# A change to a kernel

A Trainium2 kernel in Tile for eight cores. Each change is traced through the code before it is run; then its result is given, and at the end why.

## The inputs

From the reference program:

~~~python
D_MODEL = 1024
BATCH = 1
SEQ = 1024
DEPTH = 1
A_W = D_MODEL // 2
CONV_A = 31
B_W = D_MODEL // 2
CONV_B = 3
C_HEADS = 8
C_HEAD_DIM = 64
C_W = C_HEADS * C_HEAD_DIM
Q_BLOCK = 128
M_HEADS = 4
M_HEAD_DIM = 64
M_W = M_HEADS * M_HEAD_DIM
MEM_LEN = 256
N_BRANCH = 4
ALPHA = (2.0 * DEPTH) ** 0.25
BETA = (8.0 * DEPTH) ** -0.25
LN_EPS = 1e-5
SPLITS = (
    2 * A_W, A_W,
    B_W, B_W, B_W, B_W,
    C_W, C_W, C_W, C_HEADS, C_W,
    M_W, M_W,
    N_BRANCH * D_MODEL,
)
IN_COLS = sum(SPLITS)
SPLIT_CUTS = tuple(int(c) for c in np.cumsum(SPLITS)[:-1])
kernel_name = 'hybrid_gated_conformer_shortconv_fox_memxattn'
_drawn_inputs = setup_float32
def setup_float32(seed: int = 0) -> dict:
    key = jax.random.key(0)
    ks = jax.random.split(key, 20)
    f32 = jnp.float32
    nrm = lambda k, shape, scale: jax.random.normal(k, shape, f32) * scale
    return {
        'x': nrm(ks[0], (BATCH, SEQ, D_MODEL), 1.0),
        'mem': nrm(ks[1], (BATCH, MEM_LEN, D_MODEL), 1.0),
        'w_in': nrm(ks[2], (DEPTH, D_MODEL, IN_COLS), D_MODEL ** -0.5),
        'b_forget': jax.random.uniform(ks[3], (DEPTH, C_HEADS), f32, 1.0, 5.0),
        'conv_a_w': nrm(ks[4], (DEPTH, CONV_A, A_W), CONV_A ** -0.5),
        'conv_a_b': nrm(ks[5], (DEPTH, A_W), 0.02),
        'ln_a_g': 1.0 + nrm(ks[6], (DEPTH, A_W), 0.05),
        'ln_a_b': nrm(ks[7], (DEPTH, A_W), 0.02),
        'conv_b_w': nrm(ks[8], (DEPTH, CONV_B, B_W), CONV_B ** -0.5),
        'w_kv_mem': nrm(ks[9], (DEPTH, D_MODEL, 2 * M_W), D_MODEL ** -0.5),
        'mem_ln_g': 1.0 + nrm(ks[10], (D_MODEL,), 0.05),
        'mem_ln_b': nrm(ks[11], (D_MODEL,), 0.02),
        'p_a': nrm(ks[12], (DEPTH, A_W, D_MODEL), BETA * A_W ** -0.5),
        'p_b': nrm(ks[13], (DEPTH, B_W, D_MODEL), BETA * B_W ** -0.5),
        'p_c': nrm(ks[14], (DEPTH, C_W, D_MODEL), BETA * C_W ** -0.5),
        'p_m': nrm(ks[15], (DEPTH, M_W, D_MODEL), BETA * M_W ** -0.5),
        'w_out': nrm(ks[16], (DEPTH, D_MODEL, D_MODEL), BETA * D_MODEL ** -0.5),
        'ln_g': 1.0 + nrm(ks[17], (DEPTH, D_MODEL), 0.05),
        'ln_b': nrm(ks[18], (DEPTH, D_MODEL), 0.02),
    }
def setup_float32(seed=0):
    import zlib
    import numpy as np
    out = dict(_drawn_inputs(seed))
    spreads = {}
    factors = {'mem': 5.878,
     'b_forget': 188.16,
     'conv_a_b': 64.0,
     'ln_a_g': 200.0,
     'ln_a_b': 200.0,
     'w_kv_mem': 5.636,
     'mem_ln_g': 8.0,
     'mem_ln_b': 22.44,
     'p_m': 5.514,
     'ln_b': 2.909,
     'conv_a_w': 2.865,
     'conv_b_w': 8.0,
     'p_b': 8.0,
     'p_c': 64.0}
    for name, (base, spread) in spreads.items():
        noise = np.random.default_rng([zlib.crc32(name.encode()), seed]).standard_normal(out[name].shape)
        drawn = base * np.exp(spread * noise) if base else spread * noise
        out[name] = __import__('jax').numpy.asarray(drawn.astype(out[name].dtype))
    for name, factor in factors.items():
        out[name] = (out[name] * factor).astype(out[name].dtype)
    return out
def setup_inputs():
    return {k: jnp.asarray(v).astype(jnp.bfloat16) for k, v in setup_float32(0).items()}
~~~

## The kernel

This version passes the check below.

~~~python
import concourse.bass as bass
from concourse import mybir
BF = mybir.dt.bfloat16
F32 = mybir.dt.float32
ALU = mybir.AluOpType
ACT = mybir.ActivationFunctionType
AX = mybir.AxisListType
ds = bass.ds
GROUPS = [list(range(8))]
ALPHA = 2.0 ** 0.25
EPS = 1e-5
O_AU, O_AV, O_AG = 0, 512, 1024
O_BH, O_BB, O_BC, O_BG = 1536, 2048, 2560, 3072
O_Q, O_K, O_V, O_F, O_CG = 3584, 4096, 4608, 5120, 5128
O_MQ, O_MG, O_G = 5640, 5896, 6152
def input_shard_spec():
    return {}
def kernel(tc, ins, outs):
    nc = tc.nc
    x = ins["x"][0]
    mem = ins["mem"][0]
    w_in = ins["w_in"][0].rearrange("(k p) c -> p k c", p=128)
    out = outs[0][0]
    pid = nc.partition_id()
    c64 = pid * 64
    cp = tc.sbuf_pool(name="const", bufs=1)
    rp = tc.sbuf_pool(name="roll", bufs=2)
    p1 = tc.psum_pool(name="p1", bufs=4)
    p2 = tc.psum_pool(name="p2", bufs=2)
    bp = tc.sbuf_pool(name="big", bufs=9)
    PE_SP = {mybir.EngineType.PE, mybir.EngineType.SP}
    with cp as cp, rp as rp, p1 as p1, p2 as p2, bp as bp, tc.manual_schedule(engines=PE_SP):
        T = lambda shape, dt, name: cp.tile(shape, dt, name=name)
        def big(shape):
            return bp.tile(shape, BF, name="wbig")
        def ps1(dt=F32):
            return p1.tile([128, 512 if dt == F32 else 1024], dt, name="bank")
        def ps2():
            return p2.tile([128, 1024], F32, name="bank2")
        xr = []
        def load_x(lo, hi, srcap):
            for i in range(lo, hi):
                t = rp.tile([128, 1024], BF, name="xr", bufs=8)
                nc.sync.dma_start(out=t[:], in_=srcap[i * 128:(i + 1) * 128, :])
                xr.append(t)
        def wpair(name, o1, o2):
            t = T([128, 8, 128], BF, name)
            nc.sync.dma_start(out=t[:, :, 0:64], in_=w_in[:, :, ds(c64 + o1, 64)])
            nc.sync.dma_start(out=t[:, :, 64:128], in_=w_in[:, :, ds(c64 + o2, 64)])
            return t
        bfg = T([128, 1], BF, "bfg")
        nc.gpsimd.dma_start(
            out=bfg[:], in_=ins["b_forget"][:, ds(pid, 1)].to_broadcast([128, 1])
        )
        rawa = T([32, 128], BF, "rawa")
        rawb = T([4, 128], BF, "rawb")
        nc.vector.memset(rawa[:], 0.0)
        nc.vector.memset(rawb[:], 0.0)
        nc.gpsimd.dma_start(out=rawa[1:32, 0:64], in_=ins["conv_a_w"][0][:, ds(c64, 64)])
        nc.gpsimd.dma_start(out=rawa[0:31, 64:128], in_=ins["conv_a_w"][0][:, ds(c64, 64)])
        nc.gpsimd.dma_start(out=rawb[1:4, 0:64], in_=ins["conv_b_w"][0][:, ds(c64, 64)])
        nc.gpsimd.dma_start(out=rawb[0:3, 64:128], in_=ins["conv_b_w"][0][:, ds(c64, 64)])
        cab16 = T([128, 1], BF, "cab16")
        for h in range(2):
            nc.gpsimd.dma_start(
                out=cab16[64 * h:64 * h + 64, :],
                in_=ins["conv_a_b"][0, ds(c64, 64)].rearrange("(c o) -> c o", o=1),
            )
        lag16 = T([128, 4], BF, "lag16")
        lab16 = T([128, 4], BF, "lab16")
        nc.gpsimd.dma_start(out=lag16[:], in_=ins["ln_a_g"][0].rearrange("(p k) -> p k", k=4))
        nc.gpsimd.dma_start(out=lab16[:], in_=ins["ln_a_b"][0].rearrange("(p k) -> p k", k=4))
        load_x(0, 4, x)
        w_qk = wpair("w_qk", O_Q, O_K)
        load_x(4, 8, x)
        w_vf = T([128, 8, 65], BF, "w_vf")
        nc.sync.dma_start(out=w_vf[:, :, 0:64], in_=w_in[:, :, ds(c64 + O_V, 64)])
        nc.sync.dma_start(out=w_vf[:, :, 64:65], in_=w_in[:, :, ds(pid + O_F, 1)])
        w_a = wpair("w_a", O_AU, O_AV)
        w_cg = wpair("w_cg", O_CG, O_AG)
        w_b1 = wpair("w_b1", O_BC, O_BB)
        w_b2 = wpair("w_b2", O_BH, O_BG)
        xo = T([128, 1024], BF, "xo")
        nc.sync.dma_start(out=xo[:], in_=x[ds(pid * 128, 128), :])
        load_x(0, 2, mem)
        memr = xr[8:]
        w_kv = big([128, 8, 512])
        nc.sync.dma_start(out=w_kv[:], in_=ins["w_kv_mem"][0].rearrange("(k p) c -> p k c", p=128))
        mgb = T([128, 1024], BF, "mgb")
        mbb = T([128, 1024], BF, "mbb")
        nc.sync.dma_start(out=mgb[:], in_=ins["mem_ln_g"][:].unsqueeze(0).to_broadcast([128, 1024]))
        nc.sync.dma_start(out=mbb[:], in_=ins["mem_ln_b"][:].unsqueeze(0).to_broadcast([128, 1024]))
        w_m = big([128, 8, 512])
        nc.sync.dma_start(out=w_m[:], in_=w_in[:, :, O_MQ:O_MQ + 512])
        w_g = []
        for n in (3, 1, 0, 2):
            for h in range(2):
                t = big([128, 8, 512])
                o = O_G + n * 1024 + h * 512
                nc.sync.dma_start(out=t[:], in_=w_in[:, :, o:o + 512])
                w_g.append((n, h, t))
        pw = {}
        for nm, kt in (("p_m", 2), ("p_b", 4), ("p_a", 4), ("p_c", 4)):
            pw[nm] = big([128, kt, 1024])
            pat = "(k p) d -> p k d" if nm == "p_m" else "(p k) d -> p k d"
            nc.sync.dma_start(out=pw[nm][:], in_=ins[nm][0].rearrange(pat, k=kt))
        w_o = [big([128, 4, 1024]) for _ in range(2)]
        for h in range(2):
            nc.sync.dma_start(
                out=w_o[h][:],
                in_=ins["w_out"][0].rearrange("(k p) d -> p k d", p=128)[:, 4 * h:4 * h + 4, :],
            )
        lng = T([128, 1024], BF, "w_qk")
        lnb = T([128, 1024], BF, "w_a")
        nc.sync.dma_start(out=lng[:], in_=ins["ln_g"][0:1, :].to_broadcast([128, 1024]))
        nc.sync.dma_start(out=lnb[:], in_=ins["ln_b"][0:1, :].to_broadcast([128, 1024]))
        ident = T([128, 128], BF, "ident")
        nc.gpsimd.memset(ident[:], 0.0)
        nc.gpsimd.affine_select(out=ident[:], in_=ident[:], compare_op=ALU.not_equal, fill=1.0,
                                base=0, pattern=[[-1, 128]], channel_multiplier=1)
        maskn = T([128, 128], BF, "maskn")
        nc.gpsimd.memset(maskn[:], 0.0)
        nc.gpsimd.affine_select(out=maskn[:], in_=maskn[:], compare_op=ALU.is_ge, fill=-1e30,
                                base=0, pattern=[[-1, 128]], channel_multiplier=1)
        triu = T([128, 128], F32, "triu")
        nc.gpsimd.memset(triu[:], 0.0)
        nc.gpsimd.affine_select(out=triu[:], in_=triu[:], compare_op=ALU.is_gt, fill=1.0,
                                base=0, pattern=[[-1, 128]], channel_multiplier=1)
        onesf = T([128, 128], F32, "onesf")
        nc.gpsimd.memset(onesf[:], 1.0)
        nhalf = T([128, 1], F32, "nhalf")
        nc.gpsimd.memset(nhalf[:], -0.5)
        onesb = T([128, 128], BF, "onesb")
        nc.gpsimd.memset(onesb[:], 1.0)
        rev32 = T([32, 32], BF, "rev32")
        nc.gpsimd.memset(rev32[:], 0.0)
        nc.gpsimd.affine_select(out=rev32[:], in_=rev32[:], compare_op=ALU.not_equal, fill=1.0,
                                base=-31, pattern=[[1, 32]], channel_multiplier=1)
        rev4 = T([4, 4], BF, "rev4")
        nc.gpsimd.memset(rev4[:], 0.0)
        nc.gpsimd.affine_select(out=rev4[:], in_=rev4[:], compare_op=ALU.not_equal, fill=1.0,
                                base=-3, pattern=[[1, 4]], channel_multiplier=1)
        e64 = T([128, 64], BF, "e64")
        nc.vector.tensor_tensor(out=e64[:], in0=ident[:, 0:64], in1=ident[:, 64:128], op=ALU.add)
        cab = T([128, 1], F32, "cab")
        nc.vector.tensor_copy(out=cab[:], in_=cab16[:])
        bff = T([128, 1], F32, "bff")
        nc.vector.tensor_copy(out=bff[:], in_=bfg[:])
        lag = T([128, 4], F32, "lag")
        nc.vector.tensor_scalar(out=lag[:], in0=lag16[:], scalar1=0.5, scalar2=None, op0=ALU.mult)
        lab = T([128, 4], F32, "lab")
        nc.vector.tensor_scalar(out=lab[:], in0=lab16[:], scalar1=0.5, scalar2=None, op0=ALU.mult)
        flip = [0]
        def evac(out_, in_):
            flip[0] ^= 1
            if flip[0]:
                nc.vector.tensor_copy(out=out_, in_=in_)
            else:
                nc.scalar.copy(out=out_, in_=in_)
        def transpose8(dst, src):
            pt = ps1(BF)
            for k in range(8):
                nc.tensor.transpose(pt[:, k * 128:(k + 1) * 128], src[:, k * 128:(k + 1) * 128], ident[:])
            evac(dst, pt[:].rearrange("p (k r) -> p k r", k=8))
        def proj(w, h):
            ps = ps1()
            for k in range(8):
                nc.tensor.matmul(ps[:], lhsT=w[:, k, :], rhs=xT[:, k, h * 512:(h + 1) * 512],
                                 start=(k == 0), stop=(k == 7))
            return ps
        xT = T([128, 8, 1024], BF, "xT")
        qa = T([67, 1024], BF, "qa")
        ka = T([67, 1024], BF, "ka")
        nc.vector.memset(qa[64:67, :], 1.0)
        for h in range(2):
            for i in range(4 * h, 4 * h + 4):
                transpose8(xT[:, :, i * 128:(i + 1) * 128], xr[i])
            ps = proj(w_qk, h)
            sl = slice(h * 512, (h + 1) * 512)
            nc.scalar.mul(out=qa[0:64, sl], in_=ps[0:64, :], mul=0.125)
            nc.vector.tensor_copy(out=ka[0:64, sl], in_=ps[64:128, :])
        v = T([128, 8, 64], BF, "v")
        ft = T([128, 8], F32, "ft")
        for g in range(2):
            ps = ps1()
            for i4 in range(4):
                i = g * 4 + i4
                for k in range(8):
                    nc.tensor.matmul(ps[:, i4 * 65:i4 * 65 + 65], lhsT=xT[:, k, i * 128:(i + 1) * 128],
                                     rhs=w_vf[:, k, :], start=(k == 0), stop=(k == 7))
            pv = ps[:, 0:260].rearrange("p (i c) -> p i c", c=65)
            nc.vector.tensor_copy(out=v[:, g * 4:g * 4 + 4, :], in_=pv[:, :, 0:64])
            nc.vector.tensor_scalar(out=ft[:, g * 4:g * 4 + 4], in0=pv[:, :, 64], scalar1=bff[:],
                                    scalar2=None, op0=ALU.add)
        na = T([128, 8], F32, "na")
        nc.vector.scalar_tensor_tensor(out=na[:], in0=ft[:], scalar=-1.0, in1=ft[:], op0=ALU.mult, op1=ALU.min)
        ef = T([128, 8], F32, "ef")
        nc.scalar.activation(out=ef[:], in_=na[:], func=ACT.Exp)
        l1 = T([128, 8], F32, "l1")
        nc.scalar.activation(out=l1[:], in_=ef[:], func=ACT.Ln, bias=1.0)
        lf = T([128, 8], F32, "lf")
        nc.vector.scalar_tensor_tensor(out=lf[:], in0=ft[:], scalar=0.0, in1=l1[:], op0=ALU.min, op1=ALU.subtract)
        ex = T([128, 9], F32, "ex")
        nc.vector.memset(ex[:, 0:1], 0.0)
        nc.vector.tensor_tensor_scan(out=ex[:, 1:9], data0=onesf[:, 0:8], data1=lf[:], initial=0.0,
                                     op0=ALU.mult, op1=ALU.add)
        def conv_weights(raw, rev, nl, scale, name):
            ps = ps1()
            nc.tensor.matmul(ps[:, 0:nl], lhsT=raw[:], rhs=rev[:], start=True, stop=True)
            val = T([128, nl], BF, name + "v")
            nc.scalar.mul(out=val[:], in_=ps[:, 0:nl], mul=scale)
            wt = T([128, nl, 64], BF, name)
            nc.vector.tensor_tensor(
                out=wt[:],
                in0=val[:].unsqueeze(2).to_broadcast([128, nl, 64]),
                in1=e64[:].unsqueeze(1).to_broadcast([128, nl, 64]),
                op=ALU.mult,
            )
            return wt
        wca = conv_weights(rawa, rev32, 32, 0.5, "wca")
        wcb = conv_weights(rawb, rev4, 4, 1.0, "wcb")
        ha = T([128, 16 + 512], BF, "ha")
        nc.vector.memset(ha[:, 0:16], 0.0)
        def f_a(h):
            ps = proj(w_a, h)
            sg = rp.tile([64, 512], BF, name="sg")
            nc.scalar.activation(out=sg[:], in_=ps[64:128, :], func=ACT.Tanh, scale=0.5)
            for ph in range(2):
                nc.vector.scalar_tensor_tensor(
                    out=ha[64 * ph:64 * ph + 64, 16 + h * 256:16 + h * 256 + 256],
                    in0=sg[:].rearrange("p (t f) -> p t f", f=2)[:, :, ph],
                    scalar=1.0,
                    in1=ps[0:64, :].rearrange("p (t f) -> p t f", f=2)[:, :, ph],
                    op0=ALU.add, op1=ALU.mult)
        send_a = T([64, 8, 2, 128], BF, "send_a")
        send_b = T([64, 8, 2, 128], BF, "send_b")
        gc = T([64, 1024], BF, "gc")
        def f_cg(h):
            ps = proj(w_cg, h)
            th = rp.tile([128, 512], BF, name="th")
            nc.scalar.activation(out=th[:], in_=ps[:], func=ACT.Tanh, scale=0.5)
            nc.vector.scalar_tensor_tensor(out=gc[:, h * 512:(h + 1) * 512], in0=th[0:64, :], scalar=1.0,
                                           in1=ps[0:64, :], op0=ALU.add, op1=ALU.mult)
            nc.vector.scalar_tensor_tensor(
                out=send_a[:, h * 4:h * 4 + 4, 1, :],
                in0=th[64:128, :].rearrange("p (s r) -> p s r", r=128), scalar=1.0,
                in1=ps[64:128, :].rearrange("p (s r) -> p s r", r=128), op0=ALU.add, op1=ALU.mult)
        cva = {}
        def f_conva(part):
            if part == 0:
                cva["ps"] = ps1()
            psa = cva["ps"]
            for s in range(8 * part, 8 * part + 8):
                nc.tensor.matmul(psa[:], lhsT=wca[:, 2 * s:2 * s + 2, :].rearrange("p f c -> p (f c)"),
                                 rhs=ha[:, 16 - s:16 - s + 512], start=(s == 0), stop=(s == 15))
            if part == 1:
                for ph in range(2):
                    nc.scalar.activation(
                        out=send_a[:, :, 0, :].rearrange("p s (t f) -> p s t f", f=2)[:, :, :, ph],
                        in_=psa[64 * ph:64 * ph + 64, :].rearrange("p (s t) -> p s t", s=8),
                        func=ACT.Identity, bias=cab[64 * ph:64 * ph + 64, :])
        recv_a = T([128, 4, 256], BF, "recv_a")
        recv_b = T([128, 4, 256], BF, "recv_b")
        def exchange(recv, send, stream):
            with tc.collective(replica_groups=GROUPS, shared_outs=[recv[:]], sems=1, stream=stream) as cc:
                inc = cc.remote_dma_broadcast_einops(
                    recv[:], send[:].rearrange("p s t r -> p (s t r)"), remote_sem=cc.sems[0],
                    rearrange="R (c k) (S f) -> S (R c) k f", sizes={"k": 4})
                cc.wait_inc(cc.sems[0], inc, acquire=[recv[:]])
        hb = T([128, 16 + 512], BF, "hb")
        gb = T([128, 512], BF, "gb")
        nc.vector.memset(hb[:, 0:16], 0.0)
        bst = {}
        def f_b1(h):
            pA = proj(w_b1, h)
            bcb = rp.tile([128, 512], BF, name="bcb")
            nc.scalar.copy(out=bcb[:], in_=pA[:])
            bst[h] = bcb
        def f_b2(h):
            bcb = bst[h]
            pB = proj(w_b2, h)
            th = rp.tile([128, 512], BF, name="thb")
            nc.scalar.activation(out=th[64:128, :], in_=pB[64:128, :], func=ACT.Tanh, scale=0.5)
            g2 = rp.tile([128, 512], BF, name="g2b")
            nc.vector.scalar_tensor_tensor(out=g2[64:128, :], in0=th[64:128, :], scalar=1.0, in1=pB[64:128, :],
                                           op0=ALU.add, op1=ALU.mult)
            for ph in range(2):
                v2 = lambda a: a.rearrange("p (t f) -> p t f", f=2)[:, :, ph]
                nc.vector.tensor_tensor(out=hb[64 * ph:64 * ph + 64, 16 + h * 256:16 + h * 256 + 256],
                                        in0=v2(bcb[0:64, :]), in1=v2(pB[0:64, :]), op=ALU.mult)
                nc.gpsimd.tensor_tensor(out=gb[64 * ph:64 * ph + 64, h * 256:h * 256 + 256],
                                        in0=v2(bcb[64:128, :]), in1=v2(g2[64:128, :]), op=ALU.mult)
        def f_convb():
            psb = ps1()
            for s in range(2):
                nc.tensor.matmul(psb[:], lhsT=wcb[:, 2 * s:2 * s + 2, :].rearrange("p f c -> p (f c)"),
                                 rhs=hb[:, 16 - s:16 - s + 512], start=(s == 0), stop=(s == 1))
            for ph in range(2):
                nc.vector.tensor_tensor(
                    out=send_b[:, :, 0, :].rearrange("p s (t f) -> p s t f", f=2)[:, :, :, ph],
                    in0=psb[64 * ph:64 * ph + 64, :].rearrange("p (s t) -> p s t", s=8),
                    in1=gb[64 * ph:64 * ph + 64, :].rearrange("p (s t) -> p s t", s=8), op=ALU.mult)
        xTo = T([128, 8, 128], BF, "xTo")
        f_a(0)
        pc = ps1()
        nc.tensor.matmul(pc[:, 0:8], lhsT=triu[:], rhs=lf[:], start=True, stop=False)
        nc.tensor.matmul(pc[:, 0:8], lhsT=onesf[:], rhs=ex[:, 0:8], start=False, stop=True)
        hml = T([128, 8, 3], BF, "hml")
        r1 = T([128, 8], F32, "r1")
        r2 = T([128, 8], F32, "r2")
        nc.vector.tensor_scalar(out=r1[:], in0=pc[:, 0:8], scalar1=-1.0, scalar2=None, op0=ALU.mult)
        nc.vector.tensor_copy(out=hml[:, :, 0], in_=r1[:])
        nc.vector.tensor_tensor(out=r2[:], in0=r1[:], in1=hml[:, :, 0], op=ALU.subtract)
        nc.vector.tensor_copy(out=hml[:, :, 1], in_=r2[:])
        nc.vector.tensor_tensor(out=r1[:], in0=r2[:], in1=hml[:, :, 1], op=ALU.subtract)
        nc.vector.tensor_copy(out=hml[:, :, 2], in_=r1[:])
        f_a(1)
        pr = ps2()
        for j in range(8):
            nc.tensor.matmul(pr[0:3, j * 128:(j + 1) * 128], lhsT=hml[:, j, :], rhs=ident[:], start=True, stop=True)
        nc.vector.tensor_copy(out=ka[64:67, :], in_=pr[0:3, :])
        transpose8(xTo[:], xo)
        def layer_norm_stats(src, mv):
            st = rp.tile([128, 2, 6], F32, name="bnst")
            for h in range(2):
                nc.vector.bn_stats(out=st[:, h, :], in_=src[:, h * 512:(h + 1) * 512])
            nc.vector.bn_aggr(out=mv[:], in_=st[:])
            nc.vector.tensor_scalar(out=mv[:, 1:2], in0=mv[:, 1:2], scalar1=EPS, scalar2=None, op0=ALU.add)
            nc.gpsimd.tensor_tensor(out=mv[:, 1:2], in0=mv[:, 1:2], in1=nhalf[:], op=ALU.pow)
        mnT = T([128, 8, 256], BF, "mnT")
        mns = []
        def mem_ln(t):
            mv = rp.tile([128, 2], F32, name="mv")
            layer_norm_stats(memr[t], mv)
            mf = rp.tile([128, 1024], F32, name="mf", bufs=1)
            mn = rp.tile([128, 1024], BF, name="mn", bufs=2)
            nc.vector.tensor_scalar(out=mf[:], in0=memr[t][:], scalar1=mv[:, 0:1], scalar2=mv[:, 1:2],
                                    op0=ALU.subtract, op1=ALU.mult)
            nc.gpsimd.tensor_tensor(out=mf[:], in0=mf[:], in1=mgb[:], op=ALU.mult)
            nc.gpsimd.tensor_tensor(out=mn[:], in0=mf[:], in1=mbb[:], op=ALU.add)
            mns.append(mn)
        mkT = T([128, 2, 256], F32, "mkT")
        mvv = T([128, 2, 256], BF, "mvv")
        def f_mnt():
            for t in range(2):
                transpose8(mnT[:, :, t * 128:(t + 1) * 128], mns[t])
        def f_mk(j):
            ps = ps1()
            for k in range(8):
                nc.tensor.matmul(ps[:, 0:256], lhsT=w_kv[:, k, j * 128:(j + 1) * 128], rhs=mnT[:, k, :],
                                 start=(k == 0), stop=(k == 7))
            nc.scalar.copy(out=mkT[:, j, :], in_=ps[:, 0:256])
        def f_mv(t):
            ps = ps1()
            for k in range(8):
                nc.tensor.matmul(ps[:, 0:256], lhsT=mnT[:, k, t * 128:(t + 1) * 128], rhs=w_kv[:, k, 256:512],
                                 start=(k == 0), stop=(k == 7))
            nc.scalar.copy(out=mvv[:, t, :], in_=ps[:, 0:256])
        mq = T([128, 2, 128], F32, "mq")
        mgt = T([128, 2, 128], BF, "mgt")
        def f_mq(j):
            ps = ps1()
            for k in range(8):
                nc.tensor.matmul(ps[:, 0:128], lhsT=w_m[:, k, j * 128:(j + 1) * 128], rhs=xTo[:, k, :],
                                 start=(k == 0), stop=(k == 7))
            if j < 2:
                nc.scalar.mul(out=mq[:, j, :], in_=ps[:, 0:128], mul=0.125)
            else:
                th = rp.tile([128, 128], BF, name="thm")
                nc.scalar.activation(out=th[:], in_=ps[:, 0:128], func=ACT.Tanh, scale=0.5)
                nc.vector.scalar_tensor_tensor(out=mgt[:, j - 2, :], in0=th[:], scalar=1.0, in1=ps[:, 0:128],
                                               op0=ALU.add, op1=ALU.mult)
        oN = T([128, 8, 64], BF, "oN")
        S, PB, PT = {}, {}, {}
        def att_s(i):
            n = (i + 1) * 128
            ps = ps2()
            for c0 in range(0, n, 512):
                c1 = min(n, c0 + 512)
                nc.tensor.matmul(ps[:, c0:c1], lhsT=qa[:, i * 128:(i + 1) * 128], rhs=ka[:, c0:c1],
                                 start=True, stop=(c1 < n))
            nc.tensor.matmul(ps[:, n - 128:n], lhsT=ident[:], rhs=maskn[:], start=False, stop=True)
            nm = rp.tile([128, 1], F32, name="nm")
            nc.vector.reduce_max(out=nm[:], in_=ps[:, 0:n], axis=AX.X, negate=True)
            pb = rp.tile([128, 1024], BF, name="pb")
            sm = rp.tile([128, 1], F32, name="sm")
            nc.scalar.activation(out=pb[:, 0:n], in_=ps[:, 0:n], func=ACT.Exp, bias=nm[:], accum_out=sm[:])
            rs = rp.tile([128, 1], F32, name="rs")
            nc.vector.reciprocal(out=rs[:], in_=sm[:])
            PB[i] = (pb, rs)
        def att_t(i):
            n = (i + 1) * 128
            pb = PB[i][0]
            pt = ps1(BF)
            for j in range(i + 1):
                nc.tensor.transpose(pt[:, j * 128:(j + 1) * 128], pb[:, j * 128:(j + 1) * 128], ident[:])
            pbt = rp.tile([128, 1024], BF, name="pbt")
            evac(pbt[:, 0:n], pt[:, 0:n])
            PT[i] = pbt
        def att_v(i):
            pbt, rs = PT[i], PB[i][1]
            po = ps1()
            for j in range(i + 1):
                nc.tensor.matmul(po[:, 0:64], lhsT=pbt[:, j * 128:(j + 1) * 128], rhs=v[:, j, :],
                                 start=(j == 0), stop=(j == i))
            nc.vector.tensor_scalar(out=oN[:, i, :], in0=po[:, 0:64], scalar1=rs[:], scalar2=None, op0=ALU.mult)
        def f_zc():
            pt = ps1(BF)
            for i in range(8):
                nc.tensor.transpose(pt[0:64, i * 128:(i + 1) * 128], oN[:, i, :], ident[:])
            nc.vector.tensor_tensor(out=send_b[:, :, 1, :], in0=pt[0:64, :].rearrange("p (s r) -> p s r", r=128),
                                    in1=gc[:].rearrange("p (s r) -> p s r", r=128), op=ALU.mult)
        gt = T([128, 4, 1024], BF, "gt")
        def f_g(i):
            n, h, w = w_g[i]
            ps = ps1()
            for k in range(8):
                nc.tensor.matmul(ps[:], lhsT=xTo[:, k, :], rhs=w[:, k, :], start=(k == 0), stop=(k == 7))
            nc.scalar.activation(out=gt[:, n, h * 512:(h + 1) * 512], in_=ps[:], func=ACT.Tanh, scale=0.5)
        mem_ln(0)
        mem_ln(1)
        fill = [lambda: f_conva(0), lambda: f_conva(1), lambda: f_cg(0), lambda: f_cg(1), "a",
                lambda: f_b1(0), lambda: f_b2(0), lambda: f_b1(1), lambda: f_b2(1),
                f_mnt, f_convb, lambda: (f_mk(0), f_mk(1)), lambda: (f_mv(0), f_mv(1)),
                lambda: (f_mq(0), f_mq(1)), lambda: (f_mq(2), f_mq(3))] + [(lambda i=i: f_g(i)) for i in range(8)]
        def filler():
            if fill:
                f = fill.pop(0)
                if f == "a":
                    exchange(recv_a, send_a, "a")
                    f = fill.pop(0)
                f()
        att_s(0)
        att_s(1)
        filler()
        for i in range(8):
            att_t(i)
            if i < 6:
                att_s(i + 2)
            filler()
            att_v(i)
            filler()
        f_zc()
        exchange(recv_b, send_b, "b")
        psm = ps2()
        for h in range(4):
            b = 64 * (h % 2)
            sl_ = (h % 2) * 2 + h // 2
            nc.tensor.matmul(psm[:, sl_ * 256:(sl_ + 1) * 256], lhsT=mq[b:b + 64, h // 2, :],
                             rhs=mkT[b:b + 64, h // 2, :], start=True, stop=True)
        mx = T([128, 4], F32, "mx")
        nc.vector.tensor_reduce(out=mx[:], in_=psm[:].rearrange("p (h m) -> p h m", h=4), axis=AX.X, op=ALU.max,
                                negate=True)
        pm = T([128, 4, 256], BF, "pm")
        sm4 = T([128, 4], F32, "sm4")
        for h in range(4):
            nc.scalar.activation(out=pm[:, h, :], in_=psm[:, h * 256:(h + 1) * 256], func=ACT.Exp,
                                 bias=mx[:, h:h + 1], accum_out=sm4[:, h:h + 1])
        rm4 = T([128, 4], F32, "rm4")
        nc.vector.reciprocal(out=rm4[:], in_=sm4[:])
        for h in range(4):
            nc.vector.tensor_scalar(out=pm[:, h, :], in0=pm[:, h, :], scalar1=rm4[:, h:h + 1], scalar2=None,
                                    op0=ALU.mult)
        filler()
        filler()
        pt = ps1(BF)
        for h in range(4):
            for t in range(2):
                o = (h * 2 + t) * 128
                nc.tensor.transpose(pt[:, o:o + 128], pm[:, h, t * 128:(t + 1) * 128], ident[:])
        pmT = T([128, 8, 128], BF, "pmT")
        nc.vector.tensor_copy(out=pmT[:].rearrange("p a b -> p (a b)"), in_=pt[:])
        filler()
        z_m = T([128, 2, 128], BF, "z_m")
        for j in range(2):
            po = ps1()
            for hh in range(2):
                h = 2 * j + hh
                for t in range(2):
                    nc.tensor.matmul(po[64 * hh:64 * hh + 64, 0:128], lhsT=mvv[:, t, h * 64:(h + 1) * 64],
                                     rhs=pmT[:, (hh * 2 + j) * 2 + t, :], start=(t == 0), stop=(t == 1))
            nc.vector.tensor_tensor(out=z_m[:, j, :], in0=po[:, 0:128], in1=mgt[:, j, :], op=ALU.mult)
        filler()
        yv = recv_a[:, :, 0:128]
        agv = recv_a[:, :, 128:256]
        bc4 = lambda a: a.unsqueeze(1).to_broadcast([128, 4, 128])
        ps = ps1()
        for k in range(4):
            nc.tensor.matmul(ps[:, 0:128], lhsT=onesb[:], rhs=yv[:, k, :], start=(k == 0), stop=(k == 3))
        mu = T([128, 128], F32, "mu")
        nc.vector.tensor_scalar(out=mu[:], in0=ps[:, 0:128], scalar1=1.0 / 512, scalar2=None, op0=ALU.mult)
        yc = T([128, 4, 128], F32, "qa")
        nc.vector.tensor_tensor(out=yc[:], in0=yv, in1=bc4(mu[:]), op=ALU.subtract)
        sq = T([128, 4, 128], BF, "sq")
        nc.scalar.activation(out=sq[:], in_=yc[:], func=ACT.Square)
        filler()
        ps = ps1()
        for k in range(4):
            nc.tensor.matmul(ps[:, 0:1], lhsT=sq[:, k, :], rhs=onesb[:, 0:1], start=(k == 0), stop=(k == 3))
        rsc = T([128, 1], F32, "rsc")
        nc.vector.tensor_scalar(out=rsc[:], in0=ps[:, 0:1], scalar1=1.0 / 512, scalar2=EPS, op0=ALU.mult, op1=ALU.add)
        nc.gpsimd.tensor_tensor(out=rsc[:], in0=rsc[:], in1=nhalf[:], op=ALU.pow)
        dg = T([128, 128], F32, "dg")
        nc.vector.tensor_scalar(out=dg[:], in0=ident[:], scalar1=rsc[:], scalar2=None, op0=ALU.mult)
        filler()
        filler()
        ps = ps1()
        nc.tensor.matmul(ps[:, 0:128], lhsT=onesf[:], rhs=dg[:], start=True, stop=True)
        rstd = ps[:, 0:128]
        u = T([128, 4, 128], F32, "ka")
        nc.vector.tensor_tensor(out=u[:], in0=yc[:], in1=bc4(rstd), op=ALU.mult)
        ut = T([128, 4, 128], BF, "ut")
        uh = T([128, 4, 128], BF, "uh")
        for k in range(4):
            nc.scalar.activation(out=ut[:, k, :], in_=u[:, k, :], func=ACT.Tanh, bias=lab[:, k:k + 1],
                                 scale=lag[:, k:k + 1])
            nc.vector.tensor_scalar(out=uh[:, k, :], in0=u[:, k, :], scalar1=lag[:, k:k + 1],
                                    scalar2=lab[:, k:k + 1], op0=ALU.mult, op1=ALU.add)
        za = T([128, 4, 128], BF, "za")
        nc.vector.scalar_tensor_tensor(out=za[:], in0=ut[:], scalar=1.0, in1=uh[:], op0=ALU.add, op1=ALU.mult)
        nc.vector.tensor_tensor(out=za[:], in0=za[:], in1=agv, op=ALU.mult)
        while fill:
            filler()
        acc = rp.tile([128, 1024], F32, name="mf", bufs=1)
        mg = T([128, 1024], BF, "w_b1")
        def branch(n, z, kt, p, first=False, last=False):
            for h in range(2):
                sl = slice(h * 512, (h + 1) * 512)
                ps = ps1()
                for k in range(kt):
                    nc.tensor.matmul(ps[:], lhsT=z[:, k, :], rhs=p[:, k, sl], start=(k == 0), stop=(k == kt - 1))
                if first:
                    nc.vector.scalar_tensor_tensor(out=acc[:, sl], in0=gt[:, n, sl], scalar=1.0, in1=ps[:],
                                                   op0=ALU.add, op1=ALU.mult)
                else:
                    tmp = rp.tile([128, 512], F32, name="xr", bufs=8)
                    nc.vector.scalar_tensor_tensor(out=tmp[:], in0=gt[:, n, sl], scalar=1.0, in1=ps[:],
                                                   op0=ALU.add, op1=ALU.mult)
                    nc.vector.tensor_tensor(out=(mg if last else acc)[:, sl], in0=acc[:, sl], in1=tmp[:], op=ALU.add)
        xs = T([128, 1024], F32, "wca")
        nc.vector.tensor_scalar(out=xs[:], in0=xo[:], scalar1=ALPHA, scalar2=None, op0=ALU.mult)
        zbv = recv_b[:, :, 0:128]
        zcv = recv_b[:, :, 128:256]
        branch(3, z_m[:], 2, pw["p_m"], first=True)
        branch(1, zbv, 4, pw["p_b"])
        branch(0, za[:], 4, pw["p_a"])
        branch(2, zcv, 4, pw["p_c"], last=True)
        mT = T([128, 8, 128], BF, "w_cg")
        pt = ps1(BF)
        for k in range(8):
            nc.tensor.transpose(pt[:, k * 128:(k + 1) * 128], mg[:, k * 128:(k + 1) * 128], ident[:])
        nc.vector.tensor_copy(out=mT[:].rearrange("p a b -> p (a b)"), in_=pt[:])
        rr = xs
        for h in range(2):
            sl = slice(h * 512, (h + 1) * 512)
            ps = ps1()
            for k in range(8):
                nc.tensor.matmul(ps[:], lhsT=mT[:, k, :], rhs=w_o[k // 4][:, k % 4, sl], start=(k == 0), stop=(k == 7))
            nc.vector.scalar_tensor_tensor(out=rr[:, sl], in0=ps[:], scalar=0.25, in1=xs[:, sl],
                                           op0=ALU.mult, op1=ALU.add)
        mv = rp.tile([128, 2], F32, name="mv")
        layer_norm_stats(rr, mv)
        nc.vector.tensor_scalar(out=rr[:], in0=rr[:], scalar1=mv[:, 0:1], scalar2=mv[:, 1:2],
                                op0=ALU.subtract, op1=ALU.mult)
        nc.vector.tensor_tensor(out=rr[:], in0=rr[:], in1=lng[:], op=ALU.mult)
        fin = T([128, 1024], BF, "w_b2")
        nc.vector.tensor_tensor(out=fin[:], in0=rr[:], in1=lnb[:], op=ALU.add)
        allr = cp.tile([128, 8, 1024], BF, name="xT")
        with tc.collective(replica_groups=GROUPS, shared_outs=[allr[:]], sems=1) as cc:
            inc = cc.remote_dma_broadcast_einops(allr[:], fin[:], remote_sem=cc.sems[0], repeat="R p f -> S p R f")
            cc.wait_inc(cc.sems[0], inc, acquire=[allr[:]])
        nc.sync.dma_start(out=out.rearrange("(r p) d -> p r d", p=128), in_=allr[:])
~~~

## The check

Each version is built for the chip and then run in the instruction-level simulator with its race detector on. The run must end, and the outputs must be finite and agree with the reference within bounds. A version can fail by a data race, a semaphore race, a deadlock, NaN or inf, wrong values, a read of memory that it has not written, or a refusal by the build. The simulator fills memory that was never written with NaN and refuses most reads of bytes that still belong to an earlier tile. Tile gives a tile its slot at its first write; tiles of one tag take their slots in the order in which the code first writes them, while other ready work may be reordered; a deadlock over slots is found when the kernel is built. The race detector takes semaphore waits and drains, with what follows from them, as order. Queue order serves between TensorE's matmuls and transposes, except in the row-tile case below; on another engine it does not order a compute instruction's write after an earlier compute instruction's read, whatever the distance. It also counts as data races, when nothing orders them, two engines on one PSUM bank and 32-partition quadrant, reads included; two matmuls from different row tiles of one tiling mode into one bank and quadrant; and two Pool instructions in which different Q7 cores both read or both write the same 16 partitions, the cores being counted from each operand's start partition. A wait on an engine's compute instruction covers its earlier compute instructions. Most reads of SBUF or PSUM bytes last written under another tensor's name are refused, padding included.

## Change 1, to the kernel above

~~~diff
--- before.py
+++ after.py
@@ -21,15 +21,13 @@
     mem = ins["mem"][0]
     w_in = ins["w_in"][0].rearrange("(k p) c -> p k c", p=128)
     out = outs[0][0]
-    pid = nc.partition_id()
-    c64 = pid * 64
     cp = tc.sbuf_pool(name="const", bufs=1)
     rp = tc.sbuf_pool(name="roll", bufs=2)
     p1 = tc.psum_pool(name="p1", bufs=4)
     p2 = tc.psum_pool(name="p2", bufs=2)
     bp = tc.sbuf_pool(name="big", bufs=9)
-    PE_SP = {mybir.EngineType.PE, mybir.EngineType.SP}
-    with cp as cp, rp as rp, p1 as p1, p2 as p2, bp as bp, tc.manual_schedule(engines=PE_SP):
+    ORD = {mybir.EngineType.PE, mybir.EngineType.SP, mybir.EngineType.DVE, mybir.EngineType.Activation}
+    with cp as cp, rp as rp, p1 as p1, p2 as p2, bp as bp, tc.manual_schedule(engines=ORD):
         T = lambda shape, dt, name: cp.tile(shape, dt, name=name)
         def big(shape):
             return bp.tile(shape, BF, name="wbig")
@@ -48,34 +46,14 @@
             nc.sync.dma_start(out=t[:, :, 0:64], in_=w_in[:, :, ds(c64 + o1, 64)])
             nc.sync.dma_start(out=t[:, :, 64:128], in_=w_in[:, :, ds(c64 + o2, 64)])
             return t
-        bfg = T([128, 1], BF, "bfg")
-        nc.gpsimd.dma_start(
-            out=bfg[:], in_=ins["b_forget"][:, ds(pid, 1)].to_broadcast([128, 1])
-        )
-        rawa = T([32, 128], BF, "rawa")
-        rawb = T([4, 128], BF, "rawb")
-        nc.vector.memset(rawa[:], 0.0)
-        nc.vector.memset(rawb[:], 0.0)
-        nc.gpsimd.dma_start(out=rawa[1:32, 0:64], in_=ins["conv_a_w"][0][:, ds(c64, 64)])
-        nc.gpsimd.dma_start(out=rawa[0:31, 64:128], in_=ins["conv_a_w"][0][:, ds(c64, 64)])
-        nc.gpsimd.dma_start(out=rawb[1:4, 0:64], in_=ins["conv_b_w"][0][:, ds(c64, 64)])
-        nc.gpsimd.dma_start(out=rawb[0:3, 64:128], in_=ins["conv_b_w"][0][:, ds(c64, 64)])
-        cab16 = T([128, 1], BF, "cab16")
-        for h in range(2):
-            nc.gpsimd.dma_start(
-                out=cab16[64 * h:64 * h + 64, :],
-                in_=ins["conv_a_b"][0, ds(c64, 64)].rearrange("(c o) -> c o", o=1),
-            )
-        lag16 = T([128, 4], BF, "lag16")
-        lab16 = T([128, 4], BF, "lab16")
-        nc.gpsimd.dma_start(out=lag16[:], in_=ins["ln_a_g"][0].rearrange("(p k) -> p k", k=4))
-        nc.gpsimd.dma_start(out=lab16[:], in_=ins["ln_a_b"][0].rearrange("(p k) -> p k", k=4))
         load_x(0, 4, x)
+        pid = nc.sync.partition_id()
+        c64 = pid * 64
         w_qk = wpair("w_qk", O_Q, O_K)
-        load_x(4, 8, x)
         w_vf = T([128, 8, 65], BF, "w_vf")
         nc.sync.dma_start(out=w_vf[:, :, 0:64], in_=w_in[:, :, ds(c64 + O_V, 64)])
         nc.sync.dma_start(out=w_vf[:, :, 64:65], in_=w_in[:, :, ds(pid + O_F, 1)])
+        load_x(4, 8, x)
         w_a = wpair("w_a", O_AU, O_AV)
         w_cg = wpair("w_cg", O_CG, O_AG)
         w_b1 = wpair("w_b1", O_BC, O_BB)
@@ -140,6 +118,81 @@
         nc.gpsimd.memset(rev4[:], 0.0)
         nc.gpsimd.affine_select(out=rev4[:], in_=rev4[:], compare_op=ALU.not_equal, fill=1.0,
                                 base=-3, pattern=[[1, 4]], channel_multiplier=1)
+        gpid = nc.gpsimd.partition_id()
+        gc64 = gpid * 64
+        bfg = T([128, 1], BF, "bfg")
+        nc.gpsimd.dma_start(
+            out=bfg[:], in_=ins["b_forget"][:, ds(gpid, 1)].to_broadcast([128, 1])
+        )
+        rawa = T([32, 128], BF, "rawa")
+        rawb = T([4, 128], BF, "rawb")
+        nc.gpsimd.memset(rawa[:], 0.0)
+        nc.gpsimd.memset(rawb[:], 0.0)
+        nc.gpsimd.dma_start(out=rawa[1:32, 0:64], in_=ins["conv_a_w"][0][:, ds(gc64, 64)])
+        nc.gpsimd.dma_start(out=rawa[0:31, 64:128], in_=ins["conv_a_w"][0][:, ds(gc64, 64)])
+        nc.gpsimd.dma_start(out=rawb[1:4, 0:64], in_=ins["conv_b_w"][0][:, ds(gc64, 64)])
+        nc.gpsimd.dma_start(out=rawb[0:3, 64:128], in_=ins["conv_b_w"][0][:, ds(gc64, 64)])
+        cab16 = T([128, 1], BF, "cab16")
+        for h in range(2):
+            nc.gpsimd.dma_start(
+                out=cab16[64 * h:64 * h + 64, :],
+                in_=ins["conv_a_b"][0, ds(gc64, 64)].rearrange("(c o) -> c o", o=1),
+            )
+        lag16 = T([128, 4], BF, "lag16")
+        lab16 = T([128, 4], BF, "lab16")
+        nc.gpsimd.dma_start(out=lag16[:], in_=ins["ln_a_g"][0].rearrange("(p k) -> p k", k=4))
+        nc.gpsimd.dma_start(out=lab16[:], in_=ins["ln_a_b"][0].rearrange("(p k) -> p k", k=4))
+        wz = T([128, 512], BF, "pm")
+        nc.vector.memset(wz[:], 0.0)
+        lnw = T([128, 1], F32, "lnw")
+        nc.vector.memset(lnw[:], 1.0)
+        nc.scalar.activation(out=lnw[:], in_=lnw[:], func=ACT.Ln)
+        pw0 = ps2()
+        for _ in range(8):
+            nc.tensor.matmul(pw0[:, 0:512], lhsT=wz[:, 0:128], rhs=wz[:], start=True, stop=True)
+        flip = [0]
+        def evac(out_, in_):
+            flip[0] += 1
+            if flip[0] % 5 in (1, 3, 0):
+                nc.vector.tensor_copy(out=out_, in_=in_)
+            else:
+                nc.scalar.copy(out=out_, in_=in_)
+        def transpose8(dst, src):
+            pt = ps1(BF)
+            for k in range(8):
+                nc.tensor.transpose(pt[:, k * 128:(k + 1) * 128], src[:, k * 128:(k + 1) * 128], ident[:])
+            evac(dst, pt[:].rearrange("p (k r) -> p k r", k=8))
+        def proj(w, h):
+            ps = ps1()
+            for k in range(8):
+                nc.tensor.matmul(ps[:], lhsT=w[:, k, :], rhs=xT[:, k, h * 512:(h + 1) * 512],
+                                 start=(k == 0), stop=(k == 7))
+            return ps
+        xT = T([128, 8, 1024], BF, "xT")
+        qa = T([67, 1024], BF, "qa")
+        ka = T([67, 1024], BF, "ka")
+        nc.gpsimd.memset(qa[64:67, :], 1.0)
+        v = T([128, 8, 64], BF, "v")
+        ft = T([128, 8], F32, "ft")
+        def f_qk(h):
+            ps = proj(w_qk, h)
+            sl = slice(h * 512, (h + 1) * 512)
+            nc.scalar.mul(out=qa[0:64, sl], in_=ps[0:64, :], mul=0.125)
+            nc.vector.tensor_copy(out=ka[0:64, sl], in_=ps[64:128, :])
+        def f_vf(g):
+            ps = ps1()
+            for i4 in range(4):
+                i = g * 4 + i4
+                for k in range(8):
+                    nc.tensor.matmul(ps[:, i4 * 65:i4 * 65 + 65], lhsT=xT[:, k, i * 128:(i + 1) * 128],
+                                     rhs=w_vf[:, k, :], start=(k == 0), stop=(k == 7))
+            pv = ps[:, 0:260].rearrange("p (i c) -> p i c", c=65)
+            nc.vector.tensor_scalar(out=ft[:, g * 4:g * 4 + 4], in0=pv[:, :, 64], scalar1=bff[:],
+                                    scalar2=None, op0=ALU.add)
+            nc.vector.tensor_copy(out=v[:, g * 4:g * 4 + 4, :], in_=pv[:, :, 0:64])
+        for i in range(4):
+            transpose8(xT[:, :, i * 128:(i + 1) * 128], xr[i])
+        f_qk(0)
         e64 = T([128, 64], BF, "e64")
         nc.vector.tensor_tensor(out=e64[:], in0=ident[:, 0:64], in1=ident[:, 64:128], op=ALU.add)
         cab = T([128, 1], F32, "cab")
@@ -150,48 +203,26 @@
         nc.vector.tensor_scalar(out=lag[:], in0=lag16[:], scalar1=0.5, scalar2=None, op0=ALU.mult)
         lab = T([128, 4], F32, "lab")
         nc.vector.tensor_scalar(out=lab[:], in0=lab16[:], scalar1=0.5, scalar2=None, op0=ALU.mult)
-        flip = [0]
-        def evac(out_, in_):
-            flip[0] ^= 1
-            if flip[0]:
-                nc.vector.tensor_copy(out=out_, in_=in_)
-            else:
-                nc.scalar.copy(out=out_, in_=in_)
-        def transpose8(dst, src):
-            pt = ps1(BF)
-            for k in range(8):
-                nc.tensor.transpose(pt[:, k * 128:(k + 1) * 128], src[:, k * 128:(k + 1) * 128], ident[:])
-            evac(dst, pt[:].rearrange("p (k r) -> p k r", k=8))
-        def proj(w, h):
-            ps = ps1()
-            for k in range(8):
-                nc.tensor.matmul(ps[:], lhsT=w[:, k, :], rhs=xT[:, k, h * 512:(h + 1) * 512],
-                                 start=(k == 0), stop=(k == 7))
-            return ps
-        xT = T([128, 8, 1024], BF, "xT")
-        qa = T([67, 1024], BF, "qa")
-        ka = T([67, 1024], BF, "ka")
-        nc.vector.memset(qa[64:67, :], 1.0)
-        for h in range(2):
-            for i in range(4 * h, 4 * h + 4):
-                transpose8(xT[:, :, i * 128:(i + 1) * 128], xr[i])
-            ps = proj(w_qk, h)
-            sl = slice(h * 512, (h + 1) * 512)
-            nc.scalar.mul(out=qa[0:64, sl], in_=ps[0:64, :], mul=0.125)
-            nc.vector.tensor_copy(out=ka[0:64, sl], in_=ps[64:128, :])
-        v = T([128, 8, 64], BF, "v")
-        ft = T([128, 8], F32, "ft")
-        for g in range(2):
-            ps = ps1()
-            for i4 in range(4):
-                i = g * 4 + i4
-                for k in range(8):
-                    nc.tensor.matmul(ps[:, i4 * 65:i4 * 65 + 65], lhsT=xT[:, k, i * 128:(i + 1) * 128],
-                                     rhs=w_vf[:, k, :], start=(k == 0), stop=(k == 7))
-            pv = ps[:, 0:260].rearrange("p (i c) -> p i c", c=65)
-            nc.vector.tensor_copy(out=v[:, g * 4:g * 4 + 4, :], in_=pv[:, :, 0:64])
-            nc.vector.tensor_scalar(out=ft[:, g * 4:g * 4 + 4], in0=pv[:, :, 64], scalar1=bff[:],
-                                    scalar2=None, op0=ALU.add)
+        f_vf(0)
+        for i in range(4, 8):
+            transpose8(xT[:, :, i * 128:(i + 1) * 128], xr[i])
+        f_vf(1)
+        f_qk(1)
+        def conv_weights(raw, rev, nl, scale, name):
+            ps = ps1()
+            nc.tensor.matmul(ps[:, 0:nl], lhsT=raw[:], rhs=rev[:], start=True, stop=True)
+            val = T([128, nl], BF, name + "v")
+            nc.vector.tensor_scalar(out=val[:], in0=ps[:, 0:nl], scalar1=scale, scalar2=None, op0=ALU.mult)
+            wt = T([128, nl, 64], BF, name)
+            nc.gpsimd.tensor_tensor(
+                out=wt[:],
+                in0=val[:].unsqueeze(2).to_broadcast([128, nl, 64]),
+                in1=e64[:].unsqueeze(1).to_broadcast([128, nl, 64]),
+                op=ALU.mult,
+            )
+            return wt
+        wca = conv_weights(rawa, rev32, 32, 0.5, "wca")
+        wcb = conv_weights(rawb, rev4, 4, 1.0, "wcb")
         na = T([128, 8], F32, "na")
         nc.vector.scalar_tensor_tensor(out=na[:], in0=ft[:], scalar=-1.0, in1=ft[:], op0=ALU.mult, op1=ALU.min)
         ef = T([128, 8], F32, "ef")
@@ -204,23 +235,8 @@
         nc.vector.memset(ex[:, 0:1], 0.0)
         nc.vector.tensor_tensor_scan(out=ex[:, 1:9], data0=onesf[:, 0:8], data1=lf[:], initial=0.0,
                                      op0=ALU.mult, op1=ALU.add)
-        def conv_weights(raw, rev, nl, scale, name):
-            ps = ps1()
-            nc.tensor.matmul(ps[:, 0:nl], lhsT=raw[:], rhs=rev[:], start=True, stop=True)
-            val = T([128, nl], BF, name + "v")
-            nc.scalar.mul(out=val[:], in_=ps[:, 0:nl], mul=scale)
-            wt = T([128, nl, 64], BF, name)
-            nc.vector.tensor_tensor(
-                out=wt[:],
-                in0=val[:].unsqueeze(2).to_broadcast([128, nl, 64]),
-                in1=e64[:].unsqueeze(1).to_broadcast([128, nl, 64]),
-                op=ALU.mult,
-            )
-            return wt
-        wca = conv_weights(rawa, rev32, 32, 0.5, "wca")
-        wcb = conv_weights(rawb, rev4, 4, 1.0, "wcb")
         ha = T([128, 16 + 512], BF, "ha")
-        nc.vector.memset(ha[:, 0:16], 0.0)
+        nc.gpsimd.memset(ha[:, 0:16], 0.0)
         def f_a(h):
             ps = proj(w_a, h)
             sg = rp.tile([64, 512], BF, name="sg")
@@ -269,7 +285,7 @@
                 cc.wait_inc(cc.sems[0], inc, acquire=[recv[:]])
         hb = T([128, 16 + 512], BF, "hb")
         gb = T([128, 512], BF, "gb")
-        nc.vector.memset(hb[:, 0:16], 0.0)
+        nc.gpsimd.memset(hb[:, 0:16], 0.0)
         bst = {}
         def f_b1(h):
             pA = proj(w_b1, h)
@@ -380,12 +396,12 @@
                 nc.tensor.matmul(ps[:, c0:c1], lhsT=qa[:, i * 128:(i + 1) * 128], rhs=ka[:, c0:c1],
                                  start=True, stop=(c1 < n))
             nc.tensor.matmul(ps[:, n - 128:n], lhsT=ident[:], rhs=maskn[:], start=False, stop=True)
-            nm = rp.tile([128, 1], F32, name="nm")
+            nm = rp.tile([128, 1], F32, name="nm", bufs=4)
             nc.vector.reduce_max(out=nm[:], in_=ps[:, 0:n], axis=AX.X, negate=True)
             pb = rp.tile([128, 1024], BF, name="pb")
-            sm = rp.tile([128, 1], F32, name="sm")
+            sm = rp.tile([128, 1], F32, name="sm", bufs=4)
             nc.scalar.activation(out=pb[:, 0:n], in_=ps[:, 0:n], func=ACT.Exp, bias=nm[:], accum_out=sm[:])
-            rs = rp.tile([128, 1], F32, name="rs")
+            rs = rp.tile([128, 1], F32, name="rs", bufs=4)
             nc.vector.reciprocal(out=rs[:], in_=sm[:])
             PB[i] = (pb, rs)
         def att_t(i):
@@ -417,12 +433,11 @@
             for k in range(8):
                 nc.tensor.matmul(ps[:], lhsT=xTo[:, k, :], rhs=w[:, k, :], start=(k == 0), stop=(k == 7))
             nc.scalar.activation(out=gt[:, n, h * 512:(h + 1) * 512], in_=ps[:], func=ACT.Tanh, scale=0.5)
-        mem_ln(0)
-        mem_ln(1)
         fill = [lambda: f_conva(0), lambda: f_conva(1), lambda: f_cg(0), lambda: f_cg(1), "a",
-                lambda: f_b1(0), lambda: f_b2(0), lambda: f_b1(1), lambda: f_b2(1),
-                f_mnt, f_convb, lambda: (f_mk(0), f_mk(1)), lambda: (f_mv(0), f_mv(1)),
-                lambda: (f_mq(0), f_mq(1)), lambda: (f_mq(2), f_mq(3))] + [(lambda i=i: f_g(i)) for i in range(8)]
+                lambda: f_b1(0), lambda: f_b2(0), f_mnt, lambda: (f_mk(0), f_mk(1)), lambda: (f_mv(0), f_mv(1)),
+                lambda: (f_mq(0), f_mq(1)), lambda: (f_mq(2), f_mq(3)),
+                lambda: f_b1(1), lambda: f_b2(1), f_convb
+                ] + [(lambda i=i: f_g(i)) for i in range(8)]
         def filler():
             if fill:
                 f = fill.pop(0)
@@ -434,6 +449,8 @@
         att_s(1)
         filler()
         for i in range(8):
+            if i in (0, 1):
+                mem_ln(i)
             att_t(i)
             if i < 6:
                 att_s(i + 2)
@@ -536,7 +553,8 @@
                     tmp = rp.tile([128, 512], F32, name="xr", bufs=8)
                     nc.vector.scalar_tensor_tensor(out=tmp[:], in0=gt[:, n, sl], scalar=1.0, in1=ps[:],
                                                    op0=ALU.add, op1=ALU.mult)
-                    nc.vector.tensor_tensor(out=(mg if last else acc)[:, sl], in0=acc[:, sl], in1=tmp[:], op=ALU.add)
+                    eng = nc.vector if last else nc.gpsimd
+                    eng.tensor_tensor(out=(mg if last else acc)[:, sl], in0=acc[:, sl], in1=tmp[:], op=ALU.add)
         xs = T([128, 1024], F32, "wca")
         nc.vector.tensor_scalar(out=xs[:], in0=xo[:], scalar1=ALPHA, scalar2=None, op0=ALU.mult)
         zbv = recv_b[:, :, 0:128]
~~~

### Trace

1. Hunks in diff order.
 - `ORD` adds DVE and Activation to the engines kept in code order. `pid`/`c64` become SP values.
 - The small Pool loads move below the constants and use `gpid`/`gc64`; the `rawa`/`rawb` memsets go to Pool. `w_vf` loads before `load_x(4, 8, x)`.
 - New: `wz` (tag "pm"), `lnw`, `pw0` (tag "bank2"), eight warm-up matmuls. `evac` gets a five-step cycle.
 - `qa[64:67]`, `ha[:, 0:16]` and `hb[:, 0:16]` memsets move to Pool. The projections become `f_qk`, `f_vf`.
 - `conv_weights`: scaling on DVE, expansion on Pool.
 - `nm`, `sm`, `rs` get four buffers. `mem_ln` moves into the attention loop, and `fill` is reordered.
 - Branch sums other than the last go to Pool.

2. Are the register values used on the right queue? `c64` from `nc.sync.partition_id()` reaches `wpair`, `w_vf` and `xo`, all `nc.sync.dma_start`. `gc64`/`gpid` reach only `nc.gpsimd.dma_start`. `wpair` names `c64` as a free variable, and its first call follows `c64 = pid * 64`. No other printed use of `pid` remains.

3. Early order. `load_x(0,4)` and then `load_x(4,8)` still append indices 0..7, and the memory tiles are 8 and 9, so `memr = xr[8:]` is unchanged. Tag "xr" has 8 slots. Tiles 8 and 9 need slots 0 and 1, freed by `transpose8` of `xr[0]` and `xr[1]`. Those need `ident` from Pool and nothing later on SP. SP can stall there, but it proceeds.

4. Does the Pool load block wait on DVE? `nc.gpsimd.memset(rawa[:], 0.0)` and the loads into `rawa[1:32, 0:64]` and `rawa[0:31, 64:128]` overlap, so Tile orders them. The two loads touch disjoint columns. Row 0 of the left half and row 31 of the right keep the zero. DVE's `cab`, `bff`, `lag`, `lab` wait for these loads, and no load waits for DVE. `bff` is written before `f_vf(0)` in DVE order, so its reader does not precede it.

5. Warm-up. `wz` is [128,512] bf16, fully written by DVE before the matmuls. Each writes `pw0[:, 0:512]`, one 2 KiB bank, with `start=True`. Nobody reads `pw0`; its slot is free after the eighth matmul. Tag "pm" is sized by the later [128,4,256], so `wz` adds nothing. Later `pm[:, h, :]` is written for all h before its readers, so no `wz` bytes are read as `pm`. `lnw` is memset before the in-place Ln.

6. Does in-order DVE deadlock over `rs`? At i=0 the order is `att_t(0)`, `att_s(2)`, `att_v(0)`. `att_s(2)` writes `rs(2)` while `rs(0)` is still to be read by `att_v(0)`, later on the same DVE queue. Two slots would lock. With `bufs=4`, live tiles are 0, 1, 2; at i=3, 3, 4, 5; at i=7 only 7. `rs(4)` takes slot 0 at i=2, after `att_v(0)`. The same count covers `nm` and `sm`, whose readers lie within `att_s`. The line `name="rs", bufs=4` removes the cycle.

7. Other two-slot tags under code order. `pb(2)` needs `pb(0)` freed by `att_t(0)`, which precedes `att_s(2)`. `pbt(2)` needs `att_v(0)`, earlier. "bank2" is used as `pw0`, `pr`, S0, S1, S2 and so on, each finished by the max and Exp directly after it. "bank" has four slots: the longest hold is `cva["ps"]` from `f_conva(0)` to `f_conva(1)`, with only `att_t(0)` between taking a "bank" slot. `bcb`, `thb`, `g2b` have two tiles each. All releases lie earlier in code order than the acquiring write.

8. `mem_ln`. At i=1 DVE's write of the single `mf` waits for Pool's `mn` add of `mem_ln(0)`, which depends only on earlier DVE work and `mgb`, `mbb`. Those SP loads precede the first "wbig" load that has to wait for a slot (the eighth gate tile, waiting for `w_kv`). No cycle.

9. `fill` by hand. 17 calls precede `f_zc`. First call: conva0. i=0: conva1, cg0. i=1: cg1, exchange a plus b1(0). i=2: b2(0), mnt. i=3: mk, mv. i=4: mq, mq. i=5: b1(1), b2(1). i=6: convb, g0. i=7: g1, g2. `f_mnt` follows `mem_ln(1)`. `hb` and `gb` are whole before `f_convb`, and both halves of `send_b` before exchange b. `w_kv` frees at i=3, `w_m` at i=4, then gates in order, so the sixteen "wbig" loads advance.

10. Legality. `val` now comes from PSUM through DVE. Pool's `wt` multiply reads `val` and `e64`, both SBUF. The branch add on Pool reads `acc` and `tmp`, both SBUF. No Pool operand is in PSUM. The last add stays on DVE and waits for Pool's `acc`.

11. Q7 cores. `nc.gpsimd.memset(qa[64:67, :], 1.0)` starts at partition 64, so core 0 writes 64-66. `nc.gpsimd.memset(ha[:, 0:16], 0.0)` has core 4 writing 64-79. No data joins them, and both are ready early, so they may be neighbours. The Trainium skill says consecutive Pool instructions are no barrier between cores. Read literally, the check's rule could catch this pair. The bytes are disjoint, and no printed line shows whether the builder puts a wait here.
 A comparable pair stands in the kernel already: `mn` adds over 128 partitions, then the `gb` multiplies starting at 64, with only the exchange between. That does not prove order. The question stays open, as the main risk.

12. Same-bytes check on `qa`: Activation writes rows 0-63, Pool rows 64-66, and the QK matmul waits for both. In `f_qk` Activation reads `ps[0:64]` and DVE `ps[64:128]`, different quadrants.

13. Weighing. The ordering change could have deadlocked over `rs`, and `bufs=4` closes that. Buffers, operands and fill order hold. The riskiest new access is the Pool memset of `qa[64:67]` beside the 128-partition memsets: disjoint bytes, and each reader is tied to its own writer by data. No certain fault was met. The forecast is a pass, with a data race between Q7 cores as the leading alternative.

Verdict before the run: it passes the check (chance of passing: 62 in 100).

### Result

The version passed the check.

## Why change 1 passed

A near version deadlocked:

~~~text
concourse.bass_interp.DeadlockException: Deadlock detected!
Tile xT_1257 (needed by I-1259, InstRemoteDMABroadcastHostgenTriggerAnt from kernel.py::587) is waiting for a slot of tag 'xT' (without tag= or offset=, a tile's tag is its name) of pool 'const' (bufs=1); all of that tag's slots are held by xT_257.
Tile rs_597 (needed by I-598, InstReciprocal from kernel.py::405) is waiting for a slot of tag 'rs' (without tag= or offset=, a tile's tag is its name) of pool 'roll' (bufs=2); all of that tag's slots are held by rs_552, rs_562.
[cut]
~~~

From that version to this one:

~~~diff
--- before.py
+++ after.py
@@ -397,10 +397,10 @@
                                  start=True, stop=(c1 < n))
             nc.tensor.matmul(ps[:, n - 128:n], lhsT=ident[:], rhs=maskn[:], start=False, stop=True)
-            nm = rp.tile([128, 1], F32, name="nm")
+            nm = rp.tile([128, 1], F32, name="nm", bufs=4)
             nc.vector.reduce_max(out=nm[:], in_=ps[:, 0:n], axis=AX.X, negate=True)
             pb = rp.tile([128, 1024], BF, name="pb")
-            sm = rp.tile([128, 1], F32, name="sm")
+            sm = rp.tile([128, 1], F32, name="sm", bufs=4)
             nc.scalar.activation(out=pb[:, 0:n], in_=ps[:, 0:n], func=ACT.Exp, bias=nm[:], accum_out=sm[:])
-            rs = rp.tile([128, 1], F32, name="rs")
+            rs = rp.tile([128, 1], F32, name="rs", bufs=4)
             nc.vector.reciprocal(out=rs[:], in_=sm[:])
             PB[i] = (pb, rs)
~~~

The easiest place to break is the pair `att_s`/`att_v` once `ORD` keeps DVE in code order. In the loop, `att_s(i + 2)` comes before `att_v(i)`. So `nc.vector.reciprocal(out=rs[:], in_=sm[:])` for block 2 stands on the DVE queue ahead of the `tensor_scalar` in `att_v(0)` that reads `rs` of block 0 through `scalar1=rs[:]`.

The near version left `rs` at the pool's `bufs=2`. Its message says that `rs_597`, needed by an `InstReciprocal`, waits for a slot while both are held by `rs_552` and `rs_562`. Only `att_s` writes `rs`, and tiles of one tag are first written in code order, so these are blocks 2, 0 and 1. The release of block 0 stands behind the waiting reciprocal on the same in-order engine, which is a cycle. The `xT` line in the message is likely a consequence.

`name="rs", bufs=4` closes it. At most three `rs` tiles are live (i, i+1, i+2), so a reciprocal finds a slot whose last reader is already earlier in DVE order. The passing kernel before the change kept only PE and SP in code order, so DVE could run the `att_v(0)` read before that reciprocal. The rule that decides is Tile's slot rule in the check together with the code's order.

The trace in hindsight. Step 6 decided it: it found the `rs` cycle with two slots and the line that removes it.

The side counts hold. Step 6: "at i=3, 3, 4, 5; at i=7 only 7" gives live sets as block numbers, and these are right. Step 7's "with only `att_t(0)` between taking a "bank" slot" is right: `f_conva(0)` runs before the loop and `f_conva(1)` after `att_t(0)` and `att_s(2)`, and `att_s` takes "bank2". Step 9's "17 calls precede `f_zc`" holds, and "g1, g2" at i=7 agrees with it.

Two side remarks are false, and neither bears on the result. Step 2 lets `c64` reach `xo`, but that load uses `pid * 128`; `pid` is an SP value too, so the conclusion stands. Step 7 says that each "bank2" tile is finished by the max and Exp, but `pw0` has no reader and `pr` is finished by the `tensor_copy` into `ka[64:67, :]`; both are still released before the write that needs their slot.

The pass settles for the checker the doubt of step 11 about the Pool memset that starts at partition 64; it settles nothing about the chip.

To carry over. When an engine is newly held to code order, count for each rolling tag the tiles first written before the last read of the oldest one on that engine, and compare that count with `bufs`.
